# Weight-pair packing at the start of the last layer-0 FFN output projection

A Trainium2 kernel in Tile, reviewed for correctness before it was run.

## The reference

~~~python
import jax, jax.numpy as jnp
from jax import lax
import numpy as np
D_MODEL = 1024
BATCH = 1
SEQ = 512
DEPTH = 2
GRID_W = 64
CTX_LEN = 256
HEAD_DIM = 64
CONV_W = 512
CONV_K = 31
NA_HEADS = 8
NA_W = NA_HEADS * HEAD_DIM
NA_KH_MAX = 8
NA_KW = 16
NA_QCW = 16
NA_KCW = 32
NA_NCB = GRID_W // NA_QCW
GQA_Q_HEADS = 8
GQA_KV_HEADS = 2
GQA_Q_W = GQA_Q_HEADS * HEAD_DIM
GQA_KV_W = GQA_KV_HEADS * HEAD_DIM
Q_BLOCK = 128
N_BRANCH = 3
FFN_HIDDEN = ((8 * D_MODEL + 767) // 768) * 256
ROPE_THETA = 10000.0
EPS = 1e-6
NEG = -1e30
IN_SPLITS = (2 * CONV_W, NA_W, NA_W, NA_W, GQA_Q_W, GQA_KV_W, GQA_KV_W, N_BRANCH * D_MODEL)
IN_WIDTH = sum(IN_SPLITS)
kernel_name = "hybrid_conv_natten_gqa_diffusion_trunk"
def rmsnorm(x, g):
    xf = x.astype(jnp.float32)
    y = xf * lax.rsqrt(jnp.mean(xf * xf, axis=-1, keepdims=True) + EPS)
    return (y * g.astype(jnp.float32)).astype(x.dtype)
def layernorm(x, g, b):
    xf = x.astype(jnp.float32)
    mu = jnp.mean(xf, axis=-1, keepdims=True)
    var = jnp.mean(jnp.square(xf - mu), axis=-1, keepdims=True)
    y = (xf - mu) * lax.rsqrt(var + EPS)
    return (y * g.astype(jnp.float32) + b.astype(jnp.float32)).astype(x.dtype)
def modulate(h, shift, scale):
    return h * (1 + scale) + shift
def split_in(p):
    return jnp.split(p, np.cumsum(IN_SPLITS)[:-1].tolist(), axis=-1)
def heads(t, n):
    return t.reshape(t.shape[:-1] + (n, HEAD_DIM))
def axial_rope(x, pos_row, pos_col):
    half = x.shape[-1] // 2
    freqs = jnp.power(ROPE_THETA, -jnp.arange(0, half, 2, dtype=jnp.float32) / half)
    def rot(xa, pos):
        ang = pos[:, None] * freqs
        cos = jnp.cos(ang)[None, :, None, :].astype(x.dtype)
        sin = jnp.sin(ang)[None, :, None, :].astype(x.dtype)
        x1, x2 = jnp.split(xa, 2, axis=-1)
        return jnp.concatenate([x1 * cos - x2 * sin, x1 * sin + x2 * cos], axis=-1)
    return jnp.concatenate([rot(x[..., :half], pos_row), rot(x[..., half:], pos_col)], axis=-1)
def conv_branch(a, conv_w, conv_b, ln_g, ln_b, w_out):
    u = a[..., :CONV_W] * jax.nn.sigmoid(a[..., CONV_W:])
    y = lax.conv_general_dilated(
        u, conv_w[:, None, :], window_strides=(1,), padding=[(CONV_K // 2, CONV_K // 2)],
        dimension_numbers=("NWC", "WIO", "NWC"), feature_group_count=CONV_W) + conv_b
    y = jax.nn.silu(layernorm(y, ln_g, ln_b))
    return y @ w_out
def dense_attention(q, k, v):
    B, T, Hq, dh = q.shape
    Hkv = k.shape[2]
    qg = q.reshape(B, T, Hkv, Hq // Hkv, dh) * (dh ** -0.5)
    s = jnp.einsum("bqhgd,bkhd->bhgqk", qg, k).astype(jnp.float32)
    p = jax.nn.softmax(s, axis=-1).astype(v.dtype)
    return jnp.einsum("bhgqk,bkhd->bqhgd", p, v).reshape(B, T, Hq * dh)
def gqa_latent(q, k, v, kc, vc):
    B, S, Hq, dh = q.shape
    Hkv = k.shape[2]
    G = Hq // Hkv
    k_all = jnp.concatenate([k, kc], axis=1)
    v_all = jnp.concatenate([v, vc], axis=1)
    nblk = S // Q_BLOCK
    qb = jnp.moveaxis((q * (dh ** -0.5)).reshape(B, nblk, Q_BLOCK, Hkv, G, dh), 1, 0)
    def one_block(q_blk):
        s = jnp.einsum("bqhgd,bkhd->bhgqk", q_blk, k_all).astype(jnp.float32)
        p = jax.nn.softmax(s, axis=-1).astype(v.dtype)
        return jnp.einsum("bhgqk,bkhd->bqhgd", p, v_all)
    o = lax.map(one_block, qb)
    return jnp.moveaxis(o, 0, 1).reshape(B, S, Hq * dh)
def na_latent(q, k, v, kc, vc, rpb):
    B, S, H, dh = q.shape
    rows = S // GRID_W
    kh = min(NA_KH_MAX, rows)
    q_cols = np.arange(GRID_W).reshape(NA_NCB, NA_QCW)
    key_cols = (np.clip(np.arange(NA_NCB) * NA_QCW - NA_KW // 2, 0, GRID_W - NA_KCW)[:, None]
                + np.arange(NA_KCW))
    win0 = np.clip(q_cols - NA_KW // 2, 0, GRID_W - NA_KW)[..., None]
    kcols = key_cols[:, None, :]
    col_mask = jnp.asarray((kcols >= win0) & (kcols < win0 + NA_KW))
    col_bias_idx = np.clip(kcols - q_cols[..., None] + NA_KW - 1, 0, 2 * NA_KW - 2)
    qg = (q * (dh ** -0.5)).reshape(B, rows, NA_NCB, NA_QCW, H, dh)
    kg = k.reshape(B, rows, GRID_W, H, dh)
    vg = v.reshape(B, rows, GRID_W, H, dh)
    n_loc = kh * NA_KCW
    def one_row(r):
        r0 = jnp.clip(r - kh // 2, 0, rows - kh)
        kb = lax.dynamic_slice_in_dim(kg, r0, kh, axis=1)[:, :, key_cols]
        vb = lax.dynamic_slice_in_dim(vg, r0, kh, axis=1)[:, :, key_cols]
        qr = lax.dynamic_index_in_dim(qg, r, axis=1, keepdims=False)
        drow = r0 + jnp.arange(kh) - r + NA_KH_MAX - 1
        bias = rpb[:, drow][:, :, col_bias_idx].transpose(0, 2, 3, 1, 4)
        s_loc = jnp.einsum("bnqhd,bknchd->bhnqkc", qr, kb).astype(jnp.float32) + bias.astype(jnp.float32)
        s_loc = jnp.where(col_mask[:, :, None, :], s_loc, NEG).reshape(B, H, NA_NCB, NA_QCW, n_loc)
        s_ctx = jnp.einsum("bnqhd,bthd->bhnqt", qr, kc).astype(jnp.float32)
        p = jax.nn.softmax(jnp.concatenate([s_loc, s_ctx], axis=-1), axis=-1).astype(v.dtype)
        p_loc = p[..., :n_loc].reshape(B, H, NA_NCB, NA_QCW, kh, NA_KCW)
        p_ctx = p[..., n_loc:]
        return (jnp.einsum("bhnqkc,bknchd->bnqhd", p_loc, vb)
                + jnp.einsum("bhnqt,bthd->bnqhd", p_ctx, vc))
    o = lax.map(one_row, jnp.arange(rows))
    return jnp.moveaxis(o, 0, 1).reshape(B, S, H * dh)
def merge(br_a, br_b, br_c, gates, w_out):
    ga, gb, gc = jnp.split(gates, N_BRANCH, axis=-1)
    y = jax.nn.sigmoid(ga) * br_a + jax.nn.sigmoid(gb) * br_b + jax.nn.sigmoid(gc) * br_c
    return y @ w_out
def swiglu(h, w_in, w_out):
    gate, up = jnp.split(h @ w_in, 2, axis=-1)
    return (jax.nn.silu(gate) * up) @ w_out
def setup_inputs(seed: int = 0) -> dict:
    key = jax.random.key(seed)
    ks = jax.random.split(key, 23)
    L, D = DEPTH, D_MODEL
    def nrm(k, shape, s):
        return jax.random.normal(k, shape, jnp.float32) * s
    return {
        "x": nrm(ks[0], (BATCH, SEQ, D), 1.0),
        "c": nrm(ks[1], (BATCH, D), 1.0),
        "ctx": nrm(ks[2], (BATCH, CTX_LEN, D), 1.0),
        "c_ctx": nrm(ks[3], (D,), 1.0),
        "w_mod": nrm(ks[4], (L, D, 6 * D), 0.5 * D ** -0.5),
        "b_mod": nrm(ks[5], (L, 6 * D), 0.01),
        "norm1_g": 1.0 + nrm(ks[6], (L, D), 0.05),
        "norm2_g": 1.0 + nrm(ks[7], (L, D), 0.05),
        "w_in": nrm(ks[8], (L, D, IN_WIDTH), D ** -0.5),
        "conv_w": nrm(ks[9], (L, CONV_K, CONV_W), CONV_K ** -0.5),
        "conv_b": nrm(ks[10], (L, CONV_W), 0.01),
        "conv_ln_g": 1.0 + nrm(ks[11], (L, CONV_W), 0.05),
        "conv_ln_b": nrm(ks[12], (L, CONV_W), 0.01),
        "w_conv_out": nrm(ks[13], (L, CONV_W, D), CONV_W ** -0.5),
        "na_rpb": nrm(ks[14], (L, NA_HEADS, 2 * NA_KH_MAX - 1, 2 * NA_KW - 1), 0.1),
        "w_na_out": nrm(ks[15], (L, NA_W, D), NA_W ** -0.5),
        "q_norm_g": 1.0 + nrm(ks[16], (L, HEAD_DIM), 0.05),
        "k_norm_g": 1.0 + nrm(ks[17], (L, HEAD_DIM), 0.05),
        "w_gqa_out": nrm(ks[18], (L, GQA_Q_W, D), GQA_Q_W ** -0.5),
        "w_out": nrm(ks[19], (L, D, D), D ** -0.5),
        "w_ffn_in": nrm(ks[20], (L, D, 2 * FFN_HIDDEN), D ** -0.5),
        "w_ffn_out": nrm(ks[21], (L, FFN_HIDDEN, D), FFN_HIDDEN ** -0.5),
        "final_g": 1.0 + nrm(ks[22], (D,), 0.05),
    }
def reference(x, c, ctx, c_ctx, w_mod, b_mod, norm1_g, norm2_g, w_in, conv_w, conv_b, conv_ln_g,
              conv_ln_b, w_conv_out, na_rpb, w_na_out, q_norm_g, k_norm_g, w_gqa_out, w_out,
              w_ffn_in, w_ffn_out, final_g):
    S = x.shape[1]
    t = jnp.arange(S)
    pos_row = (t // GRID_W).astype(jnp.float32)
    pos_col = (t % GRID_W).astype(jnp.float32)
    silu_c = jax.nn.silu(c)
    silu_cc = jax.nn.silu(c_ctx)
    xc = ctx
    for l in range(DEPTH):
        last = l == DEPTH - 1
        sh1, sc1, g1, sh2, sc2, g2 = jnp.split((silu_c @ w_mod[l] + b_mod[l])[:, None, :], 6, axis=-1)
        csh1, csc1, cg1, csh2, csc2, cg2 = jnp.split(silu_cc @ w_mod[l] + b_mod[l], 6, axis=-1)
        h = modulate(rmsnorm(x, norm1_g[l]), sh1, sc1)
        hc = modulate(rmsnorm(xc, norm1_g[l]), csh1, csc1)
        a, naq, nak, nav, gq, gk, gv, gates = split_in(h @ w_in[l])
        ac, naqc, nakc, navc, gqc, gkc, gvc, gatesc = split_in(hc @ w_in[l])
        na_kc, na_vc = heads(nakc, NA_HEADS), heads(navc, NA_HEADS)
        g_kc = rmsnorm(heads(gkc, GQA_KV_HEADS), k_norm_g[l])
        g_vc = heads(gvc, GQA_KV_HEADS)
        br_a = conv_branch(a, conv_w[l], conv_b[l], conv_ln_g[l], conv_ln_b[l], w_conv_out[l])
        br_b = na_latent(heads(naq, NA_HEADS), heads(nak, NA_HEADS), heads(nav, NA_HEADS),
                         na_kc, na_vc, na_rpb[l]) @ w_na_out[l]
        q = axial_rope(rmsnorm(heads(gq, GQA_Q_HEADS), q_norm_g[l]), pos_row, pos_col)
        k = axial_rope(rmsnorm(heads(gk, GQA_KV_HEADS), k_norm_g[l]), pos_row, pos_col)
        br_c = gqa_latent(q, k, heads(gv, GQA_KV_HEADS), g_kc, g_vc) @ w_gqa_out[l]
        x = x + g1 * merge(br_a, br_b, br_c, gates, w_out[l])
        x = x + g2 * swiglu(modulate(rmsnorm(x, norm2_g[l]), sh2, sc2), w_ffn_in[l], w_ffn_out[l])
        if not last:
            cbr_a = conv_branch(ac, conv_w[l], conv_b[l], conv_ln_g[l], conv_ln_b[l], w_conv_out[l])
            cbr_b = dense_attention(heads(naqc, NA_HEADS), na_kc, na_vc) @ w_na_out[l]
            cq = rmsnorm(heads(gqc, GQA_Q_HEADS), q_norm_g[l])
            cbr_c = dense_attention(cq, g_kc, g_vc) @ w_gqa_out[l]
            xc = xc + cg1 * merge(cbr_a, cbr_b, cbr_c, gatesc, w_out[l])
            xc = xc + cg2 * swiglu(modulate(rmsnorm(xc, norm2_g[l]), csh2, csc2), w_ffn_in[l], w_ffn_out[l])
    return rmsnorm(x, final_g)
_drawn_inputs = setup_inputs
def setup_inputs(seed=0):
    import zlib
    import numpy as np
    out = dict(_drawn_inputs(seed))
    spreads = {}
    factors = {'b_mod': 4.298,
     'norm1_g': 6.256,
     'conv_b': 8.0,
     'conv_ln_g': 6.424,
     'conv_ln_b': 8.0,
     'na_rpb': 8.0,
     'q_norm_g': 8.0,
     'k_norm_g': 8.0}
    for name, (base, spread) in spreads.items():
        noise = np.random.default_rng([zlib.crc32(name.encode()), seed]).standard_normal(out[name].shape)
        drawn = base * np.exp(spread * noise) if base else spread * noise
        out[name] = __import__('jax').numpy.asarray(drawn.astype(out[name].dtype))
    for name, factor in factors.items():
        out[name] = (out[name] * factor).astype(out[name].dtype)
    return out
~~~

## The kernel before

This version deadlocked:

~~~text
DeadlockException: Deadlock detected!
Tile mraw_19988 (needed by I-19989, InstDMACopy from kernel.py::162) is waiting for a slot of tag 'mraw' (without tag= or offset=, a tile's tag is its name) of pool 'main' (bufs=2); all of that tag's slots are held by mraw_19982, mraw_19985.
Tile u_14271 (needed by I-14272, InstMemset from kernel.py::652) is waiting for a slot of tag 'U' of pool 'main' (bufs=6); all of that tag's slots are held by hidh_12900, hidh_13039, hidh_13317, hidl_12901, hidl_13040, hidl_13318.
Tile wraw_13825 (needed by I-13826, InstDMACopy from kernel.py::127) is waiting for a slot of tag 'wraw' (without tag= or offset=, a tile's tag is its name) of pool 'main' (bufs=2); all of that tag's slots are held by wraw_13621, wraw_13819.
Tile whi_13623 (needed by I-13625, InstTensorCopy from kernel.py::1213) is waiting for a slot of tag 'whi' (without tag= or offset=, a tile's tag is its name) of pool 'main' (bufs=3); all of that tag's slots are held by whi_13456, whi_13523, whi_13573.
If the tiles on a line above must be live at the same time, raise bufs= for their tag or give some of them another tag.
  line 1478, in kernel: with tile.TileContext(nc) as tc:
~~~

Parts that the change does not touch are left out, as marked.

~~~python
from contextlib import ExitStack
import concourse.bass as bass
import concourse.tile as tile
from concourse import mybir
from concourse._compat import with_exitstack
from concourse.masks import make_identity
F32 = mybir.dt.float32
F32R = mybir.dt.float32r
AF = mybir.ActivationFunctionType
ALU = mybir.AluOpType
AX = mybir.AxisListType
PSUM = bass.MemoryType.PSUM
DRAM = bass.MemoryType.DRAM
PE = mybir.EngineType.PE
SP = mybir.EngineType.SP
P = 128
DEPTH = 2
D = 1024
KT = D // P
SEQ = 512
CTX = 256
TOK = SEQ + CTX
EPS = 1e-6
NEG = -1e30
NPRE = 3
NB = 4
SKEW = 3
NHID = 22
HID_CHUNKS = (((0, 3), (3, 4), (7, 4), (11, 4), (15, 3), (18, 4)), ((0, 8), (8, 7), (15, 7)))
HALF = 384
TAPS = 31
PAD = 15
START = (
# ... lines 34 to 39 left out
SPLIT = "B0 B1 B3 C0 C1 C2 D0 D1 D2 D3".split()
MOD_DVE = (0, 1, 3)
BEFORE = ('k0 g0 v0 b3 b2 b5 q0 g1 b3 g2 s0 v1 s1 b5 v2 b3 s2 g3 q1 b15 v3 s3',
          'g0 v0 k0 g1 v1 b2 q0 g2 s0 b5 b3 v2 b6 s1 g3 s2 v3 q1 s3 b15')
GATES_GQA = ((8, 9, 24), (2, 10, 22))
GATES_NA = ((2, 7, 2, 2), (6, 5, 7, 6))
SHARES = ((0.45, 0.45, 0.95, 1.05), (0.35, 0.55, 0.75, 1.0))
UNITS_AHEAD = (1.5, 3)
UNITS_LEFT = (3, 3)
PACE = ((0.91, 1.15), (0.89, 1.3))
# ... lines 50 to 52 left out
JOIN_AT = (2, None, 2)
LOW_PART = (('pdpppdpp', 'pdddppdp'), ('dppppppp', 'pppddppd'), ('dppppppd', 'dppddpdp'))
MOD_SPLIT = 8
MOD_STEPS = 17
V_N1, V_N2, V_CB, V_LG, V_LB, V_CW, V_BM = 0, 8, 16, 20, 24, 28, 152
V_LAYER = 200
V_FINAL = DEPTH * V_LAYER
NVEC = V_FINAL + 8
# ... lines 61 to 63 left out
def trunk(es: ExitStack, tc: tile.TileContext, xin, cvec, vecs, gq, rope, wmod_s, wmod_t, w_in, w_gqa,
# ... lines 65 to 67 left out
    cp = es.enter_context(tc.tile_pool(name="const", bufs=1))
    mp = es.enter_context(tc.tile_pool(name="main", bufs=1))
    dp = es.enter_context(tc.tile_pool(name="spill", bufs=1, space=DRAM))
    pp = es.enter_context(tc.tile_pool(name="psum", bufs=1, space=PSUM))
    def unit(name, dt=F32):
        return mp.tile([P, TOK], dt, tag="u", bufs=31, name=name)
    def wide(name, dt=F32):
        return mp.tile([P, 816], dt, tag="U", bufs=6, name=name)
    def small(name, n):
        return mp.tile([P, n], F32, tag="sm%d" % n, bufs=8, name=name)
    PS_BUFS = dict(mm=3, s=2, t=2, o=1)
    def psum(tag, name):
        return pp.tile([P, 512], F32, tag=tag, bufs=PS_BUFS[tag], name=name)
# ... lines 81 to 84 left out
    ident = cp.tile([P, P], F32, name="ident")
    make_identity(nc, ident)
    ones = cp.tile([P, P], F32, name="ones")
    dve.memset(ones, 1.0)
    mhalf = cp.tile([P, 24], F32, name="mhalf")
    dve.memset(mhalf, -0.5)
    cT = cp.tile([P, KT, 2], F32, name="cT")
    dma.dma_start(cT, cvec)
    vec = cp.tile([P, NVEC], F32, name="vec")
    dma.dma_start(vec, vecs)
    cs = cp.tile([P, KT, 2], F32, name="cs")
    cth = cp.tile([P, KT, 2], F32, name="cth")
# ... lines 97 to 99 left out
    cs4 = cp.tile([P, KT, 4], F32R, name="cs4")
    dve.tensor_copy(cs4[:, :, 0:2], cs)
    dve.tensor_sub(cs4[:, :, 2:4], cs, f32(cs4[:, :, 0:2]))
    cs0 = cp.tile([P, KT, 4], F32, name="cs0")
    dve.memset(cs0, 0.0)
    dve.tensor_copy(cs0[:, :, 0:2], cs)
    sel = cp.tile([4, 2], F32, name="sel")
    dve.tensor_add(sel, ident[0:4, 0:2], ident[0:4, 2:4])
    mods = [cp.tile([P, 48, 2], F32, name="mods%d" % l) for l in range(DEPTH)]
    scl1 = [cp.tile([P, KT, 2], F32, name="scl1_%d" % l) for l in range(DEPTH)]
    scl2 = [cp.tile([P, KT, 2], F32, name="scl2_%d" % l) for l in range(DEPTH)]
    cb = cp.tile([P, 2, D], F32, name="cb")
    crow = dp.tile([KT, 2, P], F32, name="crow")
    hlb = cp.tile([P, DEPTH * 4], F32, name="hlb")
# ... lines 114 to 116 left out
    xd = dp.tile([KT, P, TOK], F32, name="xd")
    xm = dp.tile([KT, P, TOK], F32, name="xm")
    gd = [dp.tile([24, P, TOK], F32, name="gd%d" % l) for l in range(DEPTH)]
    od = [dp.tile([8, P, TOK], F32, name="od%d" % l) for l in range(DEPTH)]
# ... lines 121 to 124 left out
    def raw_w(src, n):
        raw = mp.tile([P, 1024], F32, tag="wraw", bufs=2, name="wraw")
        dma.dma_start(raw[:, :n], src)
        return raw
    def split_w(raw, n):
        hi = mp.tile([P, 1024], F32R, tag="whi", bufs=3, name="whi")
        lo = mp.tile([P, 1024], F32R, tag="wlo", bufs=3, name="wlo")
# ... lines 132 to 153 left out
    def mods_rest(l, blk, nv=2):
        st = {}
        f0 = blk * 4
        def piece(i, v):
            if i == 0 and v == 0:
                st["s"] = small("ms", 8)
            if v == 0:
                raw = st["raw"] = mp.tile([P, D], F32, tag="mraw", bufs=2, name="mraw")
                dma.dma_start(raw, wmod_t[l, f0 + i])
            raw = st["raw"]
            o = raw if v == nv - 1 else mp.tile([P, D], F32, tag="mprod", bufs=1, name="mprod")
# ... lines 165 to 233 left out
    def pump(n):
        while n > 0 and active:
            if next(active[0], 0) == 0:
                active.pop(0)
# ... lines 238 to 241 left out
    def weave(gens, hooks, every=1, late=None):
        live, n, behind = list(gens), 0, 0
        while live:
            live = [g for g in live if next(g, None) is not None]
            if late and n == late[1]:
                live.append(late[0])
                behind = n + 1
            if behind > 0 and live:
                next(live[-1], None)
                behind -= 1
# ... lines 252 to 281 left out
    BOTH = [(0, SEQ, 0), (SEQ, TOK, 1)]
    w2_first, w2_raw = [], []
    with (tc.tile_pool(name="start", bufs=1) as sp,
# ... lines 285 to 289 left out
        FIRST_F = dict(A=8, B=0, C=12, D=4)
        def load_block(b, k):
            raw = blk[b][k] = sp.tile([P, 1024], F32, tag="sraw", bufs=9, name="sraw")
            dma.dma_start(raw, wmod_s[FIRST_F[b] // 4, k])
        def split_hi(b, k):
            hi = blk[b]["h%d" % k] = sp.tile([P, 1024], F32R, tag="shi", bufs=3, name="shi")
            act.copy(hi, blk[b][k])
        def split_lo(b, k, eng):
            lo = blk[b]["l%d" % k] = mp.tile([P, D], F32R, tag="mraw", bufs=2, name="slo")
            eng.tensor_sub(lo, blk[b][k], f32(blk[b]["h%d" % k]))
        def mul_block(b, kk):
# ... lines 301 to 304 left out
            for i in range(2):
                k = kk * 2 + i
                for j, (c, w) in enumerate(parts):
                    pe.matmul(q["ps"][0:4, :], c[:, k, :], w[:, i * 512:i * 512 + 512],
                              start=k + j == 0, stop=k == KT - 1 and j == len(parts) - 1)
        def end_block(b, step):
            q = blk[b]
            f0 = FIRST_F[b]
            if step == "f":
                q["row"] = sp.tile([4, 512], F32, tag="srow", bufs=2, name="srow")
# ... lines 315 to 327 left out
        def vec_rows(i):
            if i == 0:
                ps = psum("t", "ct")
                pe.transpose(ps[0:2 * KT, 0:P], cs.rearrange("p k v -> p (k v)"), ident)
                row = sp.tile([2 * KT, P], F32, tag="crows", bufs=1, name="crows")
# ... lines 333 to 368 left out
        def modulate(k, eng):
            t = xr[k]
            for c0, c1, v in BOTH:
                sc, sh = scl1[0][:, k, v:v + 1], mods[0][:, k, v:v + 1]
                if v == 0 and k in MOD_DVE:
                    if eng is dve:
                        dve.tensor_scalar(t[:, c0:c1], t[:, c0:c1], sc, sh, ALU.mult, ALU.add)
# ... lines 376 to 386 left out
        def kv_part(k, low):
# ... lines 388 to 391 left out
            for t, ps in enumerate(kv0):
                for i, (a, w) in enumerate(((H[1], wh),) if low else ((H[0], wh), (H[0], wl))):
                    pe.matmul(ps[:, :256], a[k][:, t * P:(t + 1) * P], w[:, o:o + 256],
                              start=k + i == 0 and not low, stop=k == KT - 1 and low)
        def kv_hi(i):
            hi = mp.tile([P, 1024], F32R, tag="whi", bufs=3, name="whi")
            lo = mp.tile([P, 1024], F32R, tag="wlo", bufs=3, name="wlo")
# ... lines 399 to 427 left out
    for l in range(DEPTH):
        last = l == DEPTH - 1
        TQ = SEQ if last else TOK
        NTQ = TQ // P
        segs = [(0, 256, 0), (256, SEQ, 0)] if last else BOTH
        bg = []
        def bg_step(n, after=None):
            with tc.issue_after(after or last_lo[0]):
                while n > 0 and bg:
                    b = bg.pop(0)
                    if b is None:
# ... lines 439 to 473 left out
        with tc.tile_pool(name="att%d" % l, bufs=1) as ap:
            FIRST = ("s", "t", "mm", "mm") if l else ("t", "t", "mm", "s", "mm", "s")
# ... lines 476 to 497 left out
            gt = ap.tile([P, 4, 64], F32, tag="gt", bufs=1, name="gt")
# ... lines 499 to 594 left out
            def next_w():
                while len(plan) > 0 and len(ready) < 2:
                    ready.append(plan.pop(0)())
                return ready.pop(0)
# ... lines 599 to 625 left out
            UW = TQ + 2 * PAD + (0 if last else PAD)
            YW = UW - 2 * PAD
# ... lines 628 to 791 left out
            def gate(g):
                st = {}
                def part(r):
# ... lines 795 to 798 left out
                    t = ap.tile([P, 512], F32, tag="gtan", bufs=2, name="gtan")
# ... lines 800 to 805 left out
            def unit_s(u, qi):
                K = u["k"]
                qt = u["qt"][qi]
                qc = slice(qt * P, qt * P + P)
                pt = ap.tile([P, TOK], F32, tag="p", bufs=4, name="pt")
                sm = small("sm", 4)
                nm = small("nm", 4)
                Q = u["q"]
# ... lines 814 to 854 left out
            def unit_t(u, qi):
                nk = u["w"] // P
                if qi == 0:
                    u["pT"] = [ap.tile([P, 1536], F32R, tag="pT", bufs=3, name=n)[:, :2 * nk * P].rearrange(
# ... lines 859 to 861 left out
                tiles = list(range(nk))
                if u["kind"] == "na" and u["qt"][qi] != 1:
                    tiles[0:2] = 1, 0
                for k0 in range(0, nk, step):
# ... lines 866 to 873 left out
            def unit_v(u):
# ... lines 875 to 895 left out
                if u["new"]:
                    st_o["o"] = ap.tile([P, TOK], F32, tag="oe", bufs=2, name="oe")
# ... lines 898 to 900 left out
                tmp = ap.tile([P, 512], F32, tag="oh", bufs=1, name="oh")
# ... lines 902 to 913 left out
            def head_units(kind, p, sub, get):
                res = []
                for jp in range(2):
                    res.append(dict(kind=kind, jp=jp, qt=(2 * jp, 2 * jp + 1), first=jp == 0, end=jp == 1,
                                    span=SEQ, c0=0, new=sub == 0, sub=sub, done=last and sub == 1, get=get,
                                    slot=(4 if kind == "na" else 8) + p))
                if not last:
# ... lines 921 to 933 left out
            def na_get(p, sub):
                def get(u):
# ... lines 936 to 944 left out
                    if u["jp"] == 0:
                        bias_st["b"] = ap.tile([P, 2, 256], F32, tag="bias", bufs=2, name="bias")
# ... lines 947 to 1001 left out
            for b in (0, 2):
                for f in range(NPRE):
                    add([lambda f=f, b=b: branch(f, b)])
            done, cur, spent, bg0 = [0], [None], [0], [0]
            cols = 3 * KT * (24 * TQ + NTQ * 256 + 4 * (TQ + 2 * TOK)) + 4 * 9 * P
            nu = len(units)
            def advance():
                if cur[0] is None:
                    if done[0] == len(fills):
                        return None
                    cur[0] = fills[done[0]]()
                for c in cur[0]:
                    spent[0] += c
                    return c
                cur[0] = None
                done[0] += 1
                x = min(1.0, spent[0] / (cols * PACE[l][0])) ** PACE[l][1]
# ... lines 1019 to 1035 left out
            with tc.manual_schedule(engines={PE}):
# ... lines 1037 to 1051 left out
                for i, u in enumerate(units):
# ... lines 1053 to 1059 left out
                    pull(at[2])
                    if u["slot"] < 8 and u["kind"] == "na":
                        fill_to(need["nv%d" % (u["slot"] - 4)])
                    unit_v(u)
# ... lines 1064 to 1069 left out
        with tc.tile_pool(name="mrg%d" % l, bufs=1) as gp:
# ... lines 1071 to 1081 left out
            for f in range(KT):
# ... lines 1083 to 1087 left out
                h = gp.tile([P, TOK], F32R, tag="yhl", bufs=16, name="yh")
                lo = gp.tile([P, TOK], F32R, tag="yhl", bufs=16, name="yl")
                act.activation(h[:, :TQ], y[:, :TQ], AF.Copy, scale=0.5)
                dve.scalar_tensor_tensor(lo[:, :TQ], y[:, :TQ], 0.5, f32(h[:, :TQ]), ALU.mult, ALU.subtract)
                yh.append(h)
                yl.append(lo)
            bg_all()
            xts = [unit("xn") for _ in range(KT)]
            acc = unit("acc")
            H = [], []
            NL, XT, AC = l, xts, acc
            def load_o(f):
                return load_wk(w_out[l, f], KT)
            def mul_o(f, wk, seg):
                c0, c1, _ = seg
                xo = mrg["xo", f, c0] = gp.tile([P, SEQ], F32, tag="xo", bufs=2, name="xo")
                dma.dma_start(xo[:, :c1 - c0], xin[f, :, c0:c1] if l == 0 else xd[f, :, c0:c1])
                ps = mrg["po", f, c0] = psum_any("wo")
                yield from group_steps(ps, wk, yh, yl, c0, c1)
            def done_o(f, seg):
                c0, c1, v = seg
                dve.scalar_tensor_tensor(XT[f][:, c0:c1], mrg["po", f, c0][:, :c1 - c0], mods[l][:, 16 + f, v:v + 1],
                                         mrg["xo", f, c0][:, :c1 - c0], ALU.mult, ALU.add)
                square_acc(XT[f], AC, f, c0, c1)
                if not last:
                    dma.dma_start(xm[f, :, c0:c1], XT[f][:, c0:c1])
            def norms_of(segs, scl, m0, nl, pats):
                res = []
                for q in segs:
                    st = {}
                    res.append((lambda q=q, st=st: st.update(r=seg_sums(AC, q[0], q[1])),
                                lambda q=q, st=st: begin(norm_seg(XT, st["r"], q, nl, scl, m0, H, pats[q[0] > 0]))))
                return res
            manual = tc.manual_schedule(engines={PE})
            manual.__enter__()
            norms = norms_of(segs, scl2[l], 24, l, LOW_PART[2 * l])
            skewed_out(segs, TQ, load_o, mul_o, done_o, norms, SEG0_AT[2 * l], SEG0_EVERY[2 * l])
        hh, hl = H
        with tc.tile_pool(name="ffn%d" % l, bufs=1) as fp_:
            if not last:
                for blk in (10, 11):
                    bg += mods_rest(0, blk)
                for blk in range(10):
                    bg += mods_rest(1, blk, 2 if blk < 4 else 1)
                    if blk == 3:
                        bg.append(lambda: make_scale(scl1[1], 1, V_N1, 8))
                    if blk == 9:
                        bg.append(lambda: make_scale(scl2[1], 1, V_N2, 32, 1))
            else:
                for blk in (10, 11):
                    bg += mods_rest(1, blk, 1)
            chunks = HID_CHUNKS[l]
            slots = [6 if last else (NHID - 3) + 8 * 5]
            hid = {}
            def hidden(i):
                if i not in hid:
                    hid[i] = dict(sg=fp_.tile([P, TOK], F32, tag="sg", bufs=2, name="sg"),
                                  h=fp_.tile([P, TOK], F32R, tag="hid", bufs=HB, name="hidh") if last or i % 4 == 0
                                  else wide("hidh", F32R)[:, :TOK],
                                  lo=fp_.tile([P, TOK], F32R, tag="hid", bufs=HB, name="hidl")
                                  if i % (2 if last else 4) == 0 else wide("hidl", F32R)[:, :TOK])
                return hid[i]
            HB = 14 if last else 2
            def gate_f(i, c0, c1, tag=None):
                d = hidden(i)
                if "wg" not in d:
                    d["wg"] = load_wk(w_fi[l, i, 0], KT)
                ps = psum(tag, "fg") if tag else psum_any("fg")
                yield from group_steps(ps, d["wg"], hh, hl, c0, c1)
                act.activation(d["sg"][:, c0:c1], ps[:, :c1 - c0], AF.Silu)
            def up_f(i, c0, c1, tag=None):
                d = hidden(i)
                if "wu" not in d:
                    d["wu"] = load_wk(w_fi[l, i, 1], KT)
                ps = psum(tag, "fu") if tag else psum_any("fu")
                yield from group_steps(ps, d["wu"], hh, hl, c0, c1)
                sg, h, lo = d["sg"], d["h"], d["lo"]
                dve.tensor_mul(sg[:, c0:c1], ps[:, :c1 - c0], sg[:, c0:c1])
                act.copy(h[:, c0:c1], sg[:, c0:c1])
                d["done"] = dve.tensor_sub(lo[:, c0:c1], sg[:, c0:c1], f32(h[:, c0:c1])).ins
            T, sw, cur = {}, {}, [None, 0]
            def sums_of(k):
                q = {}
                def whole(i):
                    q[i] = unit("tw")
                    dve.tensor_add(q[i], f32(hh[k + i]), f32(hl[k + i]))
                def t12():
                    t = q["t"] = unit("ts")
                    a, b = q[0], q[4]
                    dve.tensor_sub(t[:, 0:HALF], a[:, HALF:TOK], a[:, 0:HALF])
                    dve.tensor_sub(t[:, HALF:TOK], b[:, HALF:TOK], t[:, 0:HALF])
                def t34():
                    t, a, b, t1 = unit("ts"), q[0], q[4], q["t"]
                    dve.tensor_sub(t[:, 0:HALF], b[:, HALF:TOK], a[:, HALF:TOK])
                    dve.tensor_sub(t[:, HALF:TOK], b[:, 0:HALF], t1[:, HALF:TOK])
                    q["t"] = t
                def part(n):
                    t = q["t"]
                    if n == 12:
                        h, lo = unit("th", F32R), unit("tl", F32R)
                    else:
                        h, lo = [fp_.tile([P, TOK], F32R, tag="T", bufs=8, name="t34") for _ in range(2)]
                    act.copy(h, t)
                    dve.tensor_sub(lo, t, f32(h))
                    T[n, k] = (h, lo)
                def t12_part():
                    t12()
                    part(12)
                def t34_part():
                    t34()
                    part(34)
                return [lambda: whole(0), lambda: whole(4), t12_part, t34_part]
            def side(name):
                c = slice(0, HALF) if name in ("B11", "B21", "T1", "T3") else slice(HALF, TOK)
                if name[0] == "B":
                    k0 = 0 if name == "B11" else 4
                    return [[t[k0 + k][:, c] for k in range(4)] for t in (hh, hl)]
                n = 12 if name in ("T1", "T2") else 34
                return [[T[n, k][j][:, c] for k in range(4)] for j in range(2)]
            def parts(src):
                if cur[1] % 2 == 0:
                    cur[0] = [mp.tile([P, 1024], F32R, tag=t, bufs=3, name=t) for t in ("whi", "wlo")]
                o = cur[1] % 2 * 512
                cur[1] += 1
                hi, lo = [t[:, o:o + 512] for t in cur[0]]
                act.copy(hi, src)
                last_lo[0] = dve.tensor_sub(lo, src, f32(hi)).ins
                return [t.rearrange("p (k f) -> p k f", k=4) for t in (hi, lo)]
            def sw_load(i):
                d = sw[i] = {}
                g, u = [fp_.tile([P, 1024], F32, tag="sr", bufs=2, name="sraw") for _ in range(2)]
                dma.dma_start(g, w_fi[l, i, 0])
                dma.dma_start(u, w_fi[l, i, 1])
                d["A11"], d["A12"], d["A21"], d["A22"] = g[:, 0:512], g[:, 512:1024], u[:, 0:512], u[:, 512:1024]
            def sw_sum(d, name, a, b, op):
                t = d[name] = fp_.tile([P, 512], F32, tag="S", bufs=4, name="ssum")
                pool.tensor_tensor(t, d[a], d[b], op)
            def sw_mul(d, bank, w, b, first):
                if first:
                    d[bank] = psum(dict(a="mm", b="s", c="t")[bank], "sw")
                wh, wl = parts(d[w])
                bh, bl = side(b)
                n = 0
                for k in range(4):
                    for x, y in ((wh, bh), (wh, bl), (wl, bh)):
                        pe.matmul(d[bank][:, :HALF], x[:, k, :], y[k], start=first and n == 0, stop=n == 11)
                        n += 1
            def snap(d, name):
                if name == "s1":
                    d["sn"] = unit("sn")
                    d["s1"], d["u2"] = d["sn"][:, 0:HALF], d["sn"][:, HALF:TOK]
                elif name == "u3":
                    d["u3"] = unit("sn")[:, 0:HALF]
                act.copy(d[name], d["a"][:, :HALF])
            def sw_head(i):
                sw_load(i)
                d = sw[i]
                sw_sum(d, "S1", "A21", "A22", ALU.add)
                sw_sum(d, "S2", "S1", "A11", ALU.subtract)
                sw_sum(d, "S3", "A11", "A21", ALU.subtract)
                sw_mul(d, "a", "A11", "B11", True)
                snap(d, "s1")
            def sw_head2(i):
                d = sw[i]
                sw_mul(d, "b", "S1", "T1", True)
            def sw_mid(i):
                d = sw[i]
                q = hidden(i)
                sg = q["sg"]
                sw_mul(d, "a", "S2", "T2", False)
                snap(d, "u2")
                sw_sum(d, "S4", "A12", "S2", ALU.subtract)
                sw_mul(d, "c", "A12", "B21", True)
                dve.tensor_add(sg[:, 0:HALF], d["c"][:, :HALF], d["s1"])
                act.activation(sg[:, 0:HALF], sg[:, 0:HALF], AF.Silu)
                sw_mul(d, "a", "S3", "T3", False)
                snap(d, "u3")
                dve.tensor_add(d["u3"], d["b"][:, :HALF], d["u3"])
            def sw_tail(i):
                d = sw.pop(i)
                q = hidden(i)
                sg = q["sg"]
                sw_mul(d, "a", "A22", "T4", False)
                dve.tensor_mul(sg[:, 0:HALF], d["a"][:, :HALF], sg[:, 0:HALF])
                sw_mul(d, "b", "S4", "B22", False)
                dve.tensor_add(sg[:, HALF:TOK], d["b"][:, :HALF], d["u2"])
                act.activation(sg[:, HALF:TOK], sg[:, HALF:TOK], AF.Silu)
                dve.tensor_mul(sg[:, HALF:TOK], sg[:, HALF:TOK], d["u3"])
                act.copy(q["h"], sg)
                q["done"] = dve.tensor_sub(q["lo"], sg, f32(q["h"])).ins
            def load_f(f):
                if not last:
                    XT[f] = unit("xt")
                    dma.dma_start(XT[f], xm[f])
                src = w_fo[l, f, :, k0:k0 + nk, :]
                wk = load_wk(src, nk) if last or not lastc else parts(raw_w(src, nk * P)[:, :nk * P])
                bg_step(-(-len(bg) // max(1, slots[0])))
                slots[0] -= 1
                return wk
            def mul_f(f, wk, seg):
                c0, c1, _ = seg
                ps = mrg["pf", f, c0] = psum_any("fo") if last or lastc else psum_out()
                yield from group_steps(ps, wk, gh, gl, c0, c1)
            def psum_out():
                turn[0] += 1
                return psum(("mm", "t", "s", "mm", "t")[turn[0] % 5], "fo")
            def done_f(f, seg):
                c0, c1, v = seg
                dve.scalar_tensor_tensor(XT[f][:, c0:c1], mrg["pf", f, c0][:, :c1 - c0], mods[l][:, 40 + f, v:v + 1],
                                         XT[f][:, c0:c1], ALU.mult, ALU.add)
                if lastc:
                    square_acc(XT[f], AC, f, c0, c1)
                    if last and c1 == SEQ and f > 0:
                        gain(f - 1)
                    if not last and v == 0:
                        dma.dma_start(xd[f, :, c0:c1], XT[f][:, c0:c1])
            for ci, (k0, nk) in enumerate(chunks):
                lastc = ci == len(chunks) - 1
                if ci == 0:
                    (c0, c1, _), (d0, d1, _) = segs
                    hooks = dict(zip(SEG1_AT[2 * l], norms[1]))
                    hooks = weave([gate_f(0, c0, c1, "mm"), up_f(0, c0, c1, "mm")], hooks,
                                  late=(gate_f(1, c0, c1, "mm"), JOIN_AT[2 * l]))
                    for a in sorted(hooks):
                        hooks[a]()
                    pump_all()
                    weave([gate_f(0, d0, d1, "o"), up_f(0, d0, d1, "s"), gate_f(1, d0, d1, "t")], {})
                    manual.__exit__(None, None, None)
                    for c0, c1 in ranges(TQ):
                        drain(up_f(1, c0, c1))
                    if not last:
                        bg[:0] = [x for k in range(4) for x in sums_of(k)]
                if ci and not last:
                    while len(T) < 8:
                        bg_step(1)
                    manual = tc.manual_schedule(engines={PE})
                    manual.__enter__()
                    if ci == 1:
                        sw_head(k0)
                        sw_head2(k0)
                    for i in range(k0, k0 + nk):
                        sw_mid(i)
                        if i + 1 < NHID:
                            sw_head(i + 1)
                        sw_tail(i)
                        if i + 1 < NHID:
                            sw_head2(i + 1)
                        bg_step(-(-len(bg) // max(1, slots[0])), hid[i]["done"])
                        slots[0] -= 1
                    manual.__exit__(None, None, None)
                for i in () if ci and not last else range(k0, k0 + nk):
                    if i >= 2:
                        for c0, c1 in ranges(TQ):
                            drain(gate_f(i, c0, c1))
                        for c0, c1 in ranges(TQ):
                            drain(up_f(i, c0, c1))
                    if i >= 1:
                        bg_step(4 if not last else -(-3 * len(bg) // max(1, slots[0])), hid[i]["done"])
                    if last:
                        slots[0] -= 3
                gh = [hid[i]["h"] for i in range(k0, k0 + nk)]
                gl = [hid[i]["lo"] for i in range(k0, k0 + nk)]
                if not lastc:
                    for f in range(KT):
                        wk = load_f(f)
                        for v, (c0, c1) in enumerate(ranges(TQ)):
                            drain(mul_f(f, wk, (c0, c1, v)))
                            done_f(f, (c0, c1, v))
                        if not last:
                            dma.dma_start(xm[f], XT[f])
                    continue
                AC = unit("acc")
                bg_all()
                H = [], []
                manual = tc.manual_schedule(engines={PE})
                manual.__enter__()
                if not last:
                    norms = norms_of(segs, scl1[1], 0, 1, LOW_PART[1])
                else:
                    def gain(k):
                        x = XT[k][:, segs[1][0]:SEQ]
                        act.activation(x, x, AF.Copy, scale=vec[:, V_FINAL + k:V_FINAL + k + 1])
                    def final(q, st):
                        c0, c1, _ = q
                        n = c1 - c0
                        ps = bcast_cols(st["r"], n // P, "s", "fbc")[0][0]
                        if c0 > 0:
                            gain(KT - 1)
                        for ks in ((0,), (1,), (2, 3), (4, 5), (6, 7)) if c0 > 0 else [(k,) for k in range(KT)]:
                            yield
                            o = unit("of")
                            for i, k in enumerate(ks):
                                x, y = XT[k][:, c0:c1], o[:, i * n:i * n + n]
                                if c0 == 0:
                                    dve.scalar_tensor_tensor(y, x, vec[:, V_FINAL + k:V_FINAL + k + 1],
                                                             ps[:, :n], ALU.mult, ALU.mult)
                                else:
                                    dve.tensor_mul(y, x, ps[:, :n])
                            m = len(ks)
                            dma.dma_start(out[ks[0]:ks[0] + m, :, c0:c1].rearrange("k p c -> p k c"),
                                          o[:, :m * n].rearrange("p (k c) -> p k c", k=m))
                    norms = []
                    for q in segs:
                        st = {}
                        norms.append((lambda q=q, st=st: st.update(r=seg_sums(AC, q[0], q[1])),
                                      lambda q=q, st=st: begin(final(q, st))))
                skewed_out(segs, TQ, load_f, mul_f, done_f, norms, SEG0_AT[2 * l + 1], SEG0_EVERY[2 * l + 1],
                           SKEW if last else 6)
                if last:
                    norms[1][0]()
                    norms[1][1]()
                    pump_all()
                    manual.__exit__(None, None, None)
def layout(i):
    import numpy as np
    L = DEPTH
    a = {k: np.asarray(v) for k, v in i.items()}
    perm = np.arange(SEQ).reshape(8, 8, 8).transpose(1, 0, 2).reshape(-1)
    def c(t):
        return np.ascontiguousarray(t)
    def fm(t):
        return t.T.reshape(KT, P, -1)
    d = {}
    d["xin"] = c(np.concatenate([fm(a["x"][0][perm]), fm(a["ctx"][0])], axis=2))
    d["cvec"] = c(np.stack([a["c"][0], a["c_ctx"]], -1).reshape(KT, P, 2).transpose(1, 0, 2))
    def cols(t, n):
        return t.reshape(n, P).T
    vs = []
    for l in range(L):
        vs += [cols(a["norm1_g"][l], 8), cols(a["norm2_g"][l], 8), cols(a["conv_b"][l], 4),
               cols(a["conv_ln_g"][l], 4), cols(a["conv_ln_b"][l], 4),
               a["conv_w"][l].reshape(TAPS, 4, P).transpose(2, 1, 0).reshape(P, 4 * TAPS),
               cols(a["b_mod"][l], 48)]
    vs.append(cols(a["final_g"], 8))
    d["vecs"] = c(np.concatenate(vs, 1))
    swap = np.arange(64).reshape(2, 2, 16)[:, ::-1].reshape(-1)
    g4 = np.stack([a["q_norm_g"], a["q_norm_g"][:, swap], a["k_norm_g"], a["k_norm_g"][:, swap]], 1)
    d["gq"] = c(np.broadcast_to(g4[:, None], (L, P, 4, 64)))
    freqs = np.power(np.float32(10000.0), -np.arange(0, 32, 2, dtype=np.float32) / np.float32(32))
    tabs = np.zeros((TOK, 2, 64), np.float32)
    tabs[:, 0] = 1.0
    for half, pos in ((0, perm // 64), (1, perm % 64)):
        ang = pos.astype(np.float32)[:, None] * freqs.astype(np.float32)
        co, si = np.cos(ang).astype(np.float32), np.sin(ang).astype(np.float32)
        b = 32 * half
        tabs[:SEQ, 0, b:b + 16] = co
        tabs[:SEQ, 0, b + 16:b + 32] = co
        tabs[:SEQ, 1, b:b + 16] = -si
        tabs[:SEQ, 1, b + 16:b + 32] = si
    d["rope"] = c(tabs.reshape(6, P, 2, 64).transpose(1, 0, 2, 3).reshape(P, TOK))
    wm = a["w_mod"]
    d["wmod_s"] = c(wm[0, :, :2048].reshape(4, 2, P, 4, 512).transpose(3, 0, 2, 1, 4).reshape(4, 4, P, 1024))
    d["wmod_t"] = c(wm.transpose(0, 2, 1).reshape(L, 48, P, D))
    def ftiles(w):
        n = w.shape[2] // P
        return w.reshape(L, KT, P, n, P).transpose(0, 3, 2, 1, 4).reshape(L, n, P, KT * P)
    w = a["w_in"]
    d["w_in"] = c(ftiles(np.concatenate([w[:, :, 0:2560], w[:, :, 3328:]], 2)))
    g = w[:, :, 2560:3328].reshape(L, 2, 4, P, 3, 256)
    d["w_gqa"] = c(g.transpose(0, 4, 1, 3, 2, 5).reshape(L, 3, 2, P, 1024))
    q = np.arange(P)
    qr, qcl = (q // 8) % 8, q % 8
    k = np.arange(256)
    kr, kcl = (k // 8) % 8, k % 8
    pad = np.pad(a["na_rpb"], ((0, 0), (0, 0), (0, 0), (0, 1)), constant_values=np.float32(NEG))
    pats = []
    for qg, kg in (((1, 2), (0, 1, 2, 3)), ((7, 0), (0, 1, 6, 7))):
        qc = (8 * np.asarray(qg)[q // 64] + qcl)[:, None]
        kc = (8 * np.asarray(kg)[k // 64] + kcl)[None, :]
        w0 = np.clip(qc - 8, 0, 48)
        inside = (kc >= w0) & (kc < w0 + 16)
        dc = np.where(inside, np.clip(kc - qc + 15, 0, 30), 31)
        dr = kr[None, :] - qr[:, None] + 7
        pats.append(pad[:, :, dr, dc])
    d["rpb"] = c(np.stack(pats, 3))
    br = np.stack([a["w_conv_out"], a["w_na_out"], a["w_gqa_out"]], 1)
    d["w_br"] = c(br.reshape(L, 3, 4, P, 4, 2, P).transpose(0, 1, 4, 3, 5, 2, 6).reshape(L, 3, 4, P, 1024))
    d["w_out"] = c(ftiles(a["w_out"]))
    d["w_fi"] = c(ftiles(a["w_ffn_in"]).reshape(L, 2, NHID, P, 1024).transpose(0, 2, 1, 3, 4))
    d["w_fo"] = c(a["w_ffn_out"].reshape(L, NHID, P, KT, P).transpose(0, 3, 2, 1, 4))
    return d, perm
def kernel(**inputs):
    import numpy as np
# ... lines 1471 to 1474 left out
    args = {k: nc.dram_tensor(k, v.shape, mybir.dt.from_np(v.dtype), kind="ExternalInput").ap()
            for k, v in arrays.items()}
    args["out"] = nc.dram_tensor("out", (KT, P, SEQ), F32, kind="ExternalOutput").ap()
# ... lines 1478 to 1485 left out
~~~

## The change

In layer 0 the FFN weights of the hidden tiles i = 3..21 and the output weights of the last chunk are split into hi/lo halves by `parts`, which packs two 512-column operands into each `whi`/`wlo` pair. The change rounds the packing counter `cur[1]` up to an even value just before output tile 0 of the last chunk. The eight output-weight tiles then occupy four whole pairs, (0,1), (2,3), (4,5) and (6,7). The six tiles whose second segment is deferred by the skew of 6 therefore fit in exactly the three slots of each tag.

~~~diff
--- before.py
+++ after.py
@@ -1276,8 +1276,10 @@
                 act.copy(q["h"], sg)
                 q["done"] = dve.tensor_sub(q["lo"], sg, f32(q["h"])).ins
             def load_f(f):
                 if not last:
+                    if lastc and f == 0:
+                        cur[1] += cur[1] % 2
                     XT[f] = unit("xt")
                     dma.dma_start(XT[f], xm[f])
                 src = w_fo[l, f, :, k0:k0 + nk, :]
                 wk = load_wk(src, nk) if last or not lastc else parts(raw_w(src, nk * P)[:, :nk * P])
~~~

## The check

The check is the build for the chip, then a run in the instruction-level simulator with its race detector on. The run must end, and the outputs must be finite and agree with the reference within bounds. The ways it can end:

A. it passes
B. a data race: two accesses to the same memory (SBUF, PSUM or DRAM) that nothing orders, a PSUM bank conflict among them
C. a semaphore race: a wait that different increments can meet, or an increment or clear that is not ordered with a wait and can change what the wait sees
D. deadlock or hang: instructions wait on each other for ever, whether the build finds the cycle, the simulator stops, or the run times out
E. NaN or inf turns up in an output or on the way
F. wrong values: finite, but they differ from the reference by more than the check allows
G. a read of memory that was never written or still holds another tile's data, or an access out of bounds
H. the build refuses the kernel: no space, an operand or instruction that the hardware rules do not allow, or a check of the builder such as low-precision accumulation
I. the chip stops the program with an error

## The review, before the run

**Counter parity.** The `parts` calls per hidden tile are A11 in `sw_head`, S1 in `sw_head2`, S2, A12 and S3 in `sw_mid`, and A22 and S4 in `sw_tail`. That is 7 calls for each of the 19 tiles i = 3..21, so 133 in all. The last one, S4 of i = 21, has index 132 and opens a new pair. Before the change output tile f0 took the upper half of that pair, and the rest fell as (f1,f2), (f3,f4), (f5,f6), (f7).

**Order of the output phase.** `skewed_out` is not shown, so the order must come from the tile numbers in the deadlock report.
- One f with its first segment costs about 25 ids: loads 6 or 8, `psum` plus 12 matmuls 13, `done_f` about 5. A second segment costs about 17.
- The gaps 13456→13523→13573→13623 are 67, 50 and 50. This fits (f1,f2) with f1's second segment issued at once, then (f3,f4), (f5,f6) and f7.
- So f0 and f1 run both segments immediately, and f2..f7 defer the second one. That matches a skew of 6 over KT = 8.
- A plain lag of six would deadlock even with aligned pairs, because f6 would need f1's pair too early. It would also need f6 and f7 loaded with no matmul between them. The next `wraw` tiles, 13819 and 13825, are six ids apart, as two consecutive `load_wk` calls of layer 1 would be.

**The old cycle.** f7 needed a fourth pair while three were held for deferred segments. PE is in manual order, so f7's first segment had to run before those segments. The other reported waits follow from this. `U` is held by the six wide hid tiles of i = 18, 19 and 21, which the same matmuls release. `wraw` is held by f7 and the first layer-1 weight. `mraw` belongs to late background work.

**After the change.** 133 becomes 134, and f0 allocates a fresh pair.
- Pair (f0,f1) needs the slot of indices 128/129 (S2, A12), whose matmuls come earlier in PE order.
- (f2,f3) follows the pair of S3 and A22. (f4,f5) follows the half-used S4 pair.
- (f6,f7) needs (f0,f1), which have finished both segments. The live set is then exactly three pairs, f2..f7.
- The first layer-1 weight waits for the second segments of f2 and f3, which precede it on PE.

**Scope.** `cur` is rebound to `[None, 0]` for each FFN. The guard `not last`, `lastc` and `f == 0` fires once. The unused upper half of S4's pair is neither written nor read.

**Algebra.** T1 = B12−B11, T2 = B22−T1, T3 = B22−B12, and the stored T4 is B21−T2, so adding A22·T4 has the right sign. Bank a passes through P1, P1+P6, +P7 and +A22·T4. Bank b holds P5 and then P5+P3. The snaps give C12 and C22 correctly.

**PSUM.** Each accumulator is its own full bank. Later products use `start=False` with no other start in that bank, so the written-bits persist, as the Trainium skill's PSUM page describes. At most two `a` tiles are live against `mm`=3; b and c fit in 2.

**Other slots.** `S` takes 4 allocations per tile, each freed before reuse. `sr`=2: the next `u` load waits for A22's split, and nothing needed by that split waits on the load. The pair left half full after i = 17 (count 107) holds one slot while `load_wk` uses the other two.

**DRAM and accumulation.** `xm` and `xd` are tracked tiles. f = 0 starts AC for both segments before any later f adds to them.

**Numerics.** The three-product hi/lo scheme keeps near-fp32 precision, and seven-product blocking loses little.

**Least trust.** The least trusted place is the deferred phase and its handoff to layer 1. PE was stuck before it, so the earlier build gives no evidence past f7. The normalisation's `s` bank shares with `psum_any`, but one `s` slot stays free and no cycle shows.

A 82, B 3, C 1, D 7, E 1, F 4, G 1, H 1, I 0.

Forecast: A.

## The result

The version read memory that it had not written, or went out of bounds.

~~~text
RuntimeError: Attempt to read data for sbuf tensor mods0_92 (id: 16) accessed memory that's uninitialized
~~~

## The repair

A later version passed the same check. Against the failing version:

~~~diff
--- before.py
+++ after.py
@@ -1086,24 +1086,29 @@
                     slots_g[0] -= 1
                 y = mrg["y", f]
                 h = gp.tile([P, TOK], F32R, tag="yhl", bufs=16, name="yh")
                 lo = gp.tile([P, TOK], F32R, tag="yhl", bufs=16, name="yl")
                 act.activation(h[:, :TQ], y[:, :TQ], AF.Copy, scale=0.5)
                 dve.scalar_tensor_tensor(lo[:, :TQ], y[:, :TQ], 0.5, f32(h[:, :TQ]), ALU.mult, ALU.subtract)
                 yh.append(h)
                 yl.append(lo)
             bg_all()
+            if l == 0:
+                for blk in (10, 11):
+                    bg += mods_rest(0, blk)
             xts = [unit("xn") for _ in range(KT)]
             acc = unit("acc")
             H = [], []
             NL, XT, AC = l, xts, acc
             def load_o(f):
-                return load_wk(w_out[l, f], KT)
+                wk = load_wk(w_out[l, f], KT)
+                bg_step(3)
+                return wk
             def mul_o(f, wk, seg):
                 c0, c1, _ = seg
                 xo = mrg["xo", f, c0] = gp.tile([P, SEQ], F32, tag="xo", bufs=2, name="xo")
                 dma.dma_start(xo[:, :c1 - c0], xin[f, :, c0:c1] if l == 0 else xd[f, :, c0:c1])
                 ps = mrg["po", f, c0] = psum_any("wo")
                 yield from group_steps(ps, wk, yh, yl, c0, c1)
             def done_o(f, seg):
                 c0, c1, v = seg
                 dve.scalar_tensor_tensor(XT[f][:, c0:c1], mrg["po", f, c0][:, :c1 - c0], mods[l][:, 16 + f, v:v + 1],
@@ -1117,22 +1122,21 @@
                     st = {}
                     res.append((lambda q=q, st=st: st.update(r=seg_sums(AC, q[0], q[1])),
                                 lambda q=q, st=st: begin(norm_seg(XT, st["r"], q, nl, scl, m0, H, pats[q[0] > 0]))))
                 return res
             manual = tc.manual_schedule(engines={PE})
             manual.__enter__()
             norms = norms_of(segs, scl2[l], 24, l, LOW_PART[2 * l])
             skewed_out(segs, TQ, load_o, mul_o, done_o, norms, SEG0_AT[2 * l], SEG0_EVERY[2 * l])
         hh, hl = H
+        bg_all()
         with tc.tile_pool(name="ffn%d" % l, bufs=1) as fp_:
             if not last:
-                for blk in (10, 11):
-                    bg += mods_rest(0, blk)
                 for blk in range(10):
                     bg += mods_rest(1, blk, 2 if blk < 4 else 1)
                     if blk == 3:
                         bg.append(lambda: make_scale(scl1[1], 1, V_N1, 8))
                     if blk == 9:
                         bg.append(lambda: make_scale(scl2[1], 1, V_N2, 32, 1))
             else:
                 for blk in (10, 11):
                     bg += mods_rest(1, blk, 1)
@@ -1224,19 +1228,20 @@
                 pool.tensor_tensor(t, d[a], d[b], op)
             def sw_mul(d, bank, w, b, first):
                 if first:
                     d[bank] = psum(dict(a="mm", b="s", c="t")[bank], "sw")
                 wh, wl = parts(d[w])
                 bh, bl = side(b)
                 n = 0
                 for k in range(4):
                     for x, y in ((wh, bh), (wh, bl), (wl, bh)):
-                        pe.matmul(d[bank][:, :HALF], x[:, k, :], y[k], start=first and n == 0, stop=n == 11)
+                        pe.matmul(d[bank][:, :HALF], x[:, k, :], y[k], start=first and n == 0, stop=n == 11,
+                                  skip_group_check=True)
                         n += 1
             def snap(d, name):
                 if name == "s1":
                     d["sn"] = unit("sn")
                     d["s1"], d["u2"] = d["sn"][:, 0:HALF], d["sn"][:, HALF:TOK]
                 elif name == "u3":
                     d["u3"] = unit("sn")[:, 0:HALF]
                 act.copy(d[name], d["a"][:, :HALF])
             def sw_head(i):
~~~

## Which parts matter

Each of these was run through the same check:

- the repair without its part at lines 1100 to 1100 (from `return load_wk(w_out[l, f], KT)`) of the failing version: passed the check
- the repair without its part at lines 1126 to 1129 (from `with tc.tile_pool(name="ffn%d" % l, bufs=1) as fp_:`) of the failing version: passed the check
- only the part of the repair at lines 1095 to 1095 (from `xts = [unit("xn") for _ in range(KT)]`) of the failing version: read memory that it had not written, or went out of bounds, as before
- only the part of the repair at lines 1100 to 1100 (from `return load_wk(w_out[l, f], KT)`) of the failing version: read memory that it had not written, or went out of bounds, as before
- only the part of the repair at lines 1126 to 1129 (from `with tc.tile_pool(name="ffn%d" % l, bufs=1) as fp_:`) of the failing version: read memory that it had not written, or went out of bounds, as before
- only the part of the repair at lines 1233 to 1233 (from `pe.matmul(d[bank][:, :HALF], x[:, k, :], y[k], start=first and n == 0,`) of the failing version: read memory that it had not written, or went out of bounds, as before

## Why

**The fault.** `done_f` in layer 0 reads output-gate columns of `mods[0]` before the code that writes them has been issued. The reading operand is `mods[l][:, 40 + f, v:v + 1]`, columns 40 to 47. `mods_rest` uses `f0 = blk * 4`, so blocks 10 and 11 produce these columns. Those blocks are queued at the top of the layer-0 FFN, by `for blk in (10, 11):` with `bg += mods_rest(0, blk)`.

They are first in `bg`, but not for long. In chunk 0, `bg[:0] = [x for k in range(4) for x in sums_of(k)]` puts 4 × 4 = 16 other steps in front. No `bg_step` call runs between the two lines.

**Count for chunk 0,** which is `(0, 3)`:
- The hidden loop calls `bg_step(4 ...)` only when `i >= 1`, so at i = 1 and i = 2. That is 8 steps, all of them sums.
- `load_f(0)` takes ceil(len(bg)/59), because `slots` is 19 + 40. Taking four i by `nv` pieces per block, the queue holds about 82 entries, so it takes 2. Total 10, still inside the 16 sums.
- To start even one piece of block 10 there, the quotient would have to reach 9, with over 472 entries queued.
- `done_f(0, ...)` then reads column 40.

At 2 steps per f the total is 24 after `load_f(7)`: 16 sums and eight pieces of block 10. Block 11 has not started. On these counts all eight f read unwritten columns in chunk 0. Since the read is issued before the write, no read-after-write dependence exists; the late write can only be made to wait for the early read. Hence the message naming `mods0`.

The `cur[1]` change has no part in this. The fault was already in the earlier version, whose build ended in a deadlock. With the pairs aligned the failure became a data read, and the repair leaves the alignment in place.

**The repair.** Against this read it does two things together: it queues blocks 10 and 11 earlier, and runs them before the FFN.
- The part at 1095 queues them after `bg_all()` and before the `w_out` projection. Alone it failed: nothing empties the queue before the 16 sums go in front.
- The part at 1100 takes 3 steps in each of eight `load_o` calls, 24 in all. Alone it failed: the queue is empty there.
- The part at 1126 adds `bg_all()` and removes the old queueing. Alone it failed: blocks 10 and 11 of layer 0 are then not queued in any printed line.
- Leaving out 1100 passed, because `bg_all()` empties the queue. Leaving out 1126 also passed, because the 24 steps suffice; the blocks are then queued a second time, which did no harm.

So 1095 with either drain removes the fault, and it is a real cure: the write now precedes the read.

**Not settled.** `skip_group_check=True` at 1233 alone did not cure the read. Every run that passed contains it, and the repair without it was not run. The failing read is in chunk 0, before any `sw_mul` in code order, so a group check on matmuls that reopen a stopped group could have come next. The code of `bg_step` and the end of `mods_rest` are left out, so the step counts assume one entry per step.

## On a chip

Yes, by the code: the chip would multiply chunk 0's output projection by whatever bytes `mods[0]` columns 40 to 47 held and add that to the residual. The values would in general be wrong, and nothing in the kernel would report it. As for the group check, the PSUM page of the Trainium skill says the last-matmul flag has no observable effect and a synchronised read in mid-accumulation is allowed, so an objection there would be the checker's alone.

## The review in hindsight

The review missed the fault and gave G a chance of 1. It covered the change, the deadlock report, the algebra, PSUM and the other slots, but never listed `mods` among the buffers with a writer and a reader.

The step that misled is "PE was stuck before it, so the earlier build gives no evidence past f7." The sentence is true, but the review used it to trust everything before f7 of the last chunk more, as if the build had vouched for it. A build that ends in a deadlock has run no instruction, so it vouches for no data at all. The review also set the queue aside with "`mraw` belongs to late background work", without asking what that work produces and who needs it.

The printed code was enough, if `bg_step(n)` takes n entries. `done_f` reads `mods[l][:, 40 + f, v:v + 1]` from chunk 0 on. The only printed producers of these columns for layer 0 are `mods_rest(0, blk)` for 10 and 11, and `bg[:0] =` puts 16 steps before them. Two calls of `bg_step(4 ...)` and a small quotient in `load_f(0)` cannot get past 16.

The parity analysis agrees with the outcome: the new failure is a data read, no deadlock, and the repair keeps the alignment. The PSUM paragraph argued from the hardware bits only and did not consider a group check; the runs do not show whether one would have objected.

## What to carry to other kernels

When work is pushed through a background queue, count the steps taken before the first reader of each result, and look for lines that insert in front of it. A dependence tracker orders a read after a write only if the write was issued first. A version that deadlocked in the build has proved nothing about its data, so after curing the deadlock check every buffer as if the kernel were new.
